# A change to a kernel

A Trainium2 kernel in Tile for eight cores. Each change is traced through the code before it is run; then its result is given, and at the end why.

## The inputs

From the reference program:

~~~python
D_MODEL = 1024
BATCH = 1
SEQ = 2048
DEPTH = 1
CHUNK = 64
MEM_LEN = 256
Q_BLOCK = 128
N_BRANCH = 4
BRANCH_W = D_MODEL // 2
N_IN_PIECES = 12
IN_COLS = N_IN_PIECES * BRANCH_W + N_BRANCH * D_MODEL
SSM_GROUP = 16
SSM_GROUPS = BRANCH_W // SSM_GROUP
SSM_STATE = 64
DT_MIN = 1e-3
DT_MAX = 1e-1
RET_HEADS = 4
RET_DK = BRANCH_W // RET_HEADS
RET_DV = BRANCH_W // RET_HEADS
DIFF_HEADS = 4
DIFF_DH = BRANCH_W // (2 * DIFF_HEADS)
DIFF_DV = 2 * DIFF_DH
MEM_HEADS = 4
MEM_DH = BRANCH_W // MEM_HEADS
ROPE_THETA = 10000.0
EPS = 1e-6
NEG_INF = -1e30
kernel_name = "hybrid_s5_retention_diffattn_memory_trunk"
~~~

The reference program's inputs, by name, type and shape, before any split over the cores:

~~~text
x: bfloat16 [1, 2048, 1024]
mem: bfloat16 [1, 256, 1024]
norm_g: bfloat16 [1, 1024]
w_in: bfloat16 [1, 1024, 10240]
ssm_lambda_re: bfloat16 [1, 32, 64]
ssm_lambda_im: bfloat16 [1, 32, 64]
ssm_log_dt: bfloat16 [1, 32]
ssm_b_re: bfloat16 [1, 32, 64, 16]
ssm_b_im: bfloat16 [1, 32, 64, 16]
ssm_c_re: bfloat16 [1, 32, 16, 64]
ssm_c_im: bfloat16 [1, 32, 16, 64]
ssm_d: bfloat16 [1, 512]
ssm_w_glu: bfloat16 [1, 512, 512]
ssm_b_glu: bfloat16 [1, 512]
diff_q_norm_g: bfloat16 [1, 64]
diff_k_norm_g: bfloat16 [1, 64]
diff_lambda_q1: bfloat16 [1, 64]
diff_lambda_k1: bfloat16 [1, 64]
diff_lambda_q2: bfloat16 [1, 64]
diff_lambda_k2: bfloat16 [1, 64]
diff_head_norm_g: bfloat16 [1, 128]
mem_norm_g: bfloat16 [1, 1024]
w_mem_kv: bfloat16 [1, 1024, 1024]
mem_q_norm_g: bfloat16 [1, 128]
mem_k_norm_g: bfloat16 [1, 128]
w_branch: bfloat16 [1, 4, 512, 1024]
b_merge: bfloat16 [1, 4, 1024]
w_out: bfloat16 [1, 1024, 1024]
~~~

## The kernel

This version passes the check below. Parts that the changes do not touch are left out, as marked.

~~~python
import contextlib
import math
import numpy as np
import ml_dtypes
import concourse.bass as bass
import concourse.tile as tile
from concourse import mybir
ACT = mybir.ActivationFunctionType
OP = mybir.AluOpType
AX = mybir.AxisListType
BF = mybir.dt.bfloat16
FH = mybir.dt.float16
F32 = mybir.dt.float32
bf16 = ml_dtypes.bfloat16
NC = 8
EPS = 1e-6
MAGIC = 12582912.0
LNEXP = "natural_log_exp_and_others"
def input_shard_spec():
    ax = ("core_a", "core_b", "hbm")
    return {
        "w_mem_kv": (None, None, ax),
        "ssm_lambda_re": (None, ax, None),
        "ssm_lambda_im": (None, ax, None),
        "ssm_log_dt": (None, ax),
        "ssm_b_re": (None, ax, None, None),
        "ssm_b_im": (None, ax, None, None),
        "ssm_c_re": (None, ax, None, None),
        "ssm_c_im": (None, ax, None, None),
        "ssm_d": (None, ax),
    }
def _tables():
    S = 2048
    pos = np.arange(S, dtype=np.float32)
    dinv = (np.float32(10000.0) ** (-np.arange(0, 64, 2, dtype=np.float32) / np.float32(64))).astype(np.float32)
    rinv = (1.0 / (np.float32(10000.0) ** np.linspace(0.0, 1.0, 64, dtype=np.float32))).astype(np.float32)
    da = (pos[:, None] * dinv[None]).astype(np.float32)
    ra = (pos[:, None] * rinv[None]).astype(np.float32)
    p = np.arange(128)
    cd = np.cos(da)[:, p % 32].T
    sd = (np.sin(da)[:, p % 32] * np.where((p % 64) < 32, -1.0, 1.0)[None]).T
    cr = np.cos(ra)[:, p % 64].T
    sr = (np.sin(ra)[:, p % 64] * np.where(p < 64, -1.0, 1.0)[None]).T
    tab = np.zeros((NC, 128, 4, 256), np.float16)
    mask = np.zeros((NC, 128, 512), np.float32)
    g64 = np.zeros((NC, 128, 1), np.float32)
    lg = np.log1p(-(2.0 ** (-5.0 - np.arange(4, dtype=np.float64))))
    for c in range(NC):
        tok = np.concatenate([64 * (8 * j + c) + np.arange(64) for j in range(4)])
        for n, t in enumerate((cd, sd, cr, sr)):
            tab[c, :, n, :] = t[:, tok].astype(np.float16)
        mask[c] = np.where(np.arange(512)[None] // 64 <= c, 0.0, -1e30)
        g64[c] = np.exp(64 * lg[c // 2])
    i = np.arange(64)
    sc = 128 ** -0.5
    rmask = np.zeros((128, 4, 128), np.float32)
    for h in range(4):
        m = np.exp(np.abs(i[:, None] - i[None]) * lg[h]) * sc
        rmask[:64, h, :64] = m
        rmask[64:, h, 64:] = m
    qdec = np.broadcast_to(np.exp((i[None] + 1.0) * lg[:, None])[None], (128, 4, 64))
    kdec = (np.exp((63.0 - np.tile(i, 2)[:, None]) * lg[None]) * sc)
    c16 = np.zeros((128, 1280), np.float16)
    c16[:, 0:128] = np.eye(128)
    c16[:, 128:256] = np.eye(128)[p ^ 32]
    c16[:, 256:384] = np.eye(128)[p ^ 64]
    c16[:, 384:448] = np.concatenate([np.eye(64), np.eye(64)])
    c16[:, 512:768] = qdec.reshape(128, 256)
    c16[:, 768:1280] = rmask.reshape(128, 512)
    cb = np.zeros((128, 512), np.float32)
    cb[:, 0:128] = 1.0
    cb[:, 128:256] = np.kron(np.eye(2), np.ones((64, 64)))
    cb[:, 256:384] = np.eye(128)
    cb[:, 384:512] = np.eye(128)[p ^ 64]
    c32 = np.zeros((128, 268), np.float32)
    c32[:, 0:4] = kdec
    c32[:, 4] = np.where(p < 64, 1.0, -1.0)
    c32[:, 8:8 + 257] = np.arange(257)[None]
    return tab, mask.astype(bf16), g64, c16, cb.astype(bf16), c32
def kernel(tc, ins, outs):
    nc = tc.nc
    ctx_ok = nc.allow_non_contiguous_dma(reason="small parameter rows")
    with ctx_ok:
        _body(tc, nc, ins, outs[0])
def _body(tc, nc, ins, out):
    _main(tc, nc, ins, out)
def _main(tc, nc, ins, out):
    V, A, G, T, SY = nc.vector, nc.scalar, nc.gpsimd, nc.tensor, nc.sync
    RG = [list(range(NC))]
    tab_n, mask_n, g64_n, c16_n, cb_n, c32_n = _tables()
    tab_d = nc.inline_tensor(tab_n, name="tab_c")
    mask_d = nc.inline_tensor(mask_n, name="mask_c")
    g64_d = nc.inline_tensor(g64_n, name="g64_c")
    c16_d = nc.inline_tensor(c16_n, name="c16_c")
    cb_d = nc.inline_tensor(cb_n, name="cb_c")
    c32_d = nc.inline_tensor(c32_n, name="c32_c")
    pools = [
        tc.sbuf_pool(name="cst", bufs=1),
        tc.sbuf_pool(name="wp", bufs=5),
        tc.sbuf_pool(name="wk", bufs=2),
        tc.sbuf_pool(name="att", bufs=2),
        tc.sbuf_pool(name="e4p", bufs=4),
        tc.sbuf_pool(name="e2p", bufs=8),
        tc.sbuf_pool(name="tmp_", bufs=2),
        tc.tile_pool(name="drp", bufs=1, space=bass.MemoryType.DRAM),
        tc.psum_pool(name="psc", bufs=2),
        tc.psum_pool(name="pps", bufs=2),
        tc.psum_pool(name="xps", bufs=2),
    ]
    cst, wp, wk, att, e4p, e2p, tmp_, drp, psc, pps, xps = [p.__enter__() for p in pools]
    def sc_tile(name="sc"):
        return psc.tile([128, 1024], F32, name=name, tag="sc")
    def ps_tile(shape=(128, 512), dt=F32, name="ps"):
        return pps.tile(list(shape), dt, name=name, tag="ps")
    def x_tile(shape=(128, 512), name="xp"):
        return xps.tile(list(shape), F32, name=name, tag="xp")
    def xs_tile(shape):
        return wk.tile(shape, BF, name="xs", tag="xs", bufs=2)
    def e4(shape, dt, name):
        return e4p.tile(list(shape), dt, name=name, tag="e4")
    def e2(shape, dt, name):
        return e2p.tile(list(shape), dt, name=name, tag="e2")
    def t2k(shape, dt, name):
        return wk.tile(list(shape), dt, name=name, tag="t2k", bufs=2)
    kall = cst.tile([128, 8, 4, 256], FH, name="kall")
    vall = cst.tile([128, 8, 2, 512], BF, name="vall")
    srx = cst.tile([128, 8, 4, 64], BF, name="srx")
    u_rd = drp.tile([8, 64, 8, 32], BF, name="u_rd")
    mall = cst.tile([128, 8, 256], FH, name="mall")
    stxd = drp.tile([8, 128, 4, 64], BF, name="stxd")
    z_rd = drp.tile([8, 64, 8, 32], BF, name="z_rd")
    upd = drp.tile([64, 8, 8, 32], BF, name="upd")
    zpd = drp.tile([64, 8, 8, 32], BF, name="zpd")
    shared = [kall[:, :, 0:2], vall[:], srx[:], u_rd[:], mall[:], stxd[:], z_rd[:], kall[:, :, 2:4]]
    cctx = tc.collective(replica_groups=RG, shared_outs=shared, sems=len(shared))
    cc = cctx.__enter__()
    def exch(n, src, pat, a2a):
        dst = shared[n]
        kw = {"rearrange": pat} if a2a else {"repeat": pat}
        inc = cc.remote_dma_broadcast_einops(dst, src, remote_sem=cc.sems[n], **kw)
        cc.wait_inc(cc.sems[n], inc, acquire=[dst])
    epsb = cst.tile([128, 1], F32, name="epsb")
    V.memset(epsb[:], EPS)
    pid = SY.partition_id()
    x_sb = e4([128, 2, 1024], BF, "x_sb")
    x_v = ins["x"][0].rearrange("(jt jj r i) d -> jt jj r i d", jt=2, jj=2, r=8)
    def xload(dst):
        for jt in range(2):
            SY.dma_start(out=dst[:, jt, :], in_=x_v[jt, :, bass.ds(pid, 1), :, :].rearrange("jj o i d -> jj (o i) d"))
    xload(x_sb)
    sqbd = e4([128, 4, 4, 128], BF, "sqbd")
    V.memset(sqbd[:].bitcast(F32), 0.0)
    vpa = cst.tile([10, 128], BF, name="vpa")
    A.dma_start(out=vpa[0:8, :], in_=ins["norm_g"].rearrange("o (k p) -> (o k) p", p=128))
    A.preload_act_table_set(LNEXP)
    c16 = cst.tile([128, 1280], FH, name="c16")
    A.dma_start(out=c16[:], in_=c16_d[:, :])
    cb = cst.tile([128, 512], BF, name="cb")
    A.dma_start(out=cb[:], in_=cb_d[:, :])
    dup2 = lambda ap: ap.unsqueeze(1).to_broadcast([1, 2, 64])
    G.dma_start(out=vpa[8:9].rearrange("o (n p) -> o n p", n=2), in_=dup2(ins["diff_k_norm_g"][:, :]))
    G.dma_start(out=vpa[9:10].rearrange("o (n p) -> o n p", n=2), in_=dup2(ins["diff_q_norm_g"][:, :]))
    ssp = _ssm_loads(nc, ins, cst)
    vpb = cst.tile([64, 128], BF, name="vpb")
    vrows = {"g": 0, "kg": 8, "qg": 9}
    nrow = 10
    def vload(key, ap, rows):
        nonlocal nrow
        SY.dma_start(out=vpb[nrow - 10:nrow - 10 + rows], in_=ap)
        vrows[key] = nrow
        nrow += rows
    def vloads():
        vload("mg", ins["mem_norm_g"].rearrange("o (k p) -> (o k) p", p=128), 8)
        vload("hng", ins["diff_head_norm_g"][:, :], 1)
        vload("mqg", ins["mem_q_norm_g"][:, :], 1)
        vload("mkg", ins["mem_k_norm_g"][:, :], 1)
        vload("bmg", ins["b_merge"].rearrange("o n (k p) -> (o n k) p", p=128), 32)
        vload("bgl", ins["ssm_b_glu"].rearrange("o (k p) -> (o k) p", p=128), 4)
# ... lines 179 to 189 left out
    def wload(src, after=None):
        t = wp.tile([128, 8, 512], BF, name="w", tag="w")
        d = SY.dma_start(out=t[:], in_=src)
        if after is not None:
            tc.add_manual_dep(d.ins, after.name, mybir.DependencyInfo(mybir.DependencyClass.Sync, mybir.DependencyReason.DATA),
                              reason="the exchange goes first")
        return t
    def wblk(b, after=None):
        return wload(w_in[:, :, b * 512:(b + 1) * 512], after)
    w_k = wblk(7)
    tab = cst.tile([128, 4, 256], FH, name="tab")
    SY.dma_start(out=tab[:], in_=tab_d[bass.ds(pid, 1), :, :, :].rearrange("o p n t -> p (o n) t"))
    c32 = cst.tile([128, 268], F32, name="c32")
    SY.dma_start(out=c32[:], in_=c32_d[:, :])
    w_v = wblk(8)
    w_u = wblk(0)
    w_q = wblk(6)
    mask = cst.tile([128, 512], BF, name="mask")
    SY.dma_start(out=mask[:], in_=mask_d[bass.ds(pid, 1), :, :].rearrange("o p t -> p (o t)"))
    mem_sb = e4([128, 2, 1024], BF, "mem_sb")
    SY.dma_start(out=mem_sb[:], in_=ins["mem"][0].rearrange("(t p) d -> p t d", p=128))
    lv = xs_tile([128, 4, 64])
    for n, key in enumerate(("diff_lambda_q1", "diff_lambda_k1", "diff_lambda_q2", "diff_lambda_k2")):
        SY.dma_start(out=lv[:, n, :], in_=ins[key][0:1, :].to_broadcast([128, 64]))
    vloads()
    qbd = cst.tile([128, 4, 4, 128], FH, name="qbd")
    V.memset(qbd[:], 0.0)
    Gp = cst.tile([128, 4, 16, 16], BF, name="Gp")
    V.memset(Gp[:], 0.0)
    BBp = cst.tile([128, 4, 15, 16], BF, name="BBp")
    V.memset(BBp[:], 0.0)
    def rsqrt(dst, src, scale):
        A.activation(dst, src, ACT.Ln, bias=epsb[:], scale=scale)
        return A.activation(dst, dst, ACT.Exp, scale=-0.5)
    def rsqrt_small(dst, src, scale, n):
        I32 = mybir.dt.int32
        xe = cst.tile([128, n], F32, name="nwx")
        a = cst.tile([128, n], F32, name="nwa")
        V.tensor_scalar(xe[:], src, scale, EPS, OP.mult, OP.add)
        V.tensor_scalar(dst.bitcast(I32), xe[:].bitcast(I32), -0.5, 1597463007.0, OP.mult, OP.add)
        for _ in range(3):
            V.tensor_tensor(a[:], dst, dst, OP.mult)
            V.scalar_tensor_tensor(a[:], a[:], -0.5, xe[:], OP.mult, OP.mult)
            V.scalar_tensor_tensor(dst, a[:], 1.5, dst, OP.add, OP.mult)
    vpT = cst.tile([128, 64], F32, name="vpT")
    def vcol(key, n=0):
        return vpT[:, vrows[key] + n:vrows[key] + n + 1]
    pwm = ps_tile(name="pwm")
    zer = Gp[:].rearrange("p a b c -> p (a b c)")
    def warm(n):
        for _ in range(n):
            T.matmul(pwm[:], zer[:, 0:128], zer[:, 0:512], start=True, stop=True)
    warm(13)
    def norm_stat(src, nm):
        ss = cst.tile([128, 2], F32, name=nm + "ss")
        rr = cst.tile([128, 2], F32, name=nm + "rr")
        junk = t2k([128, 1024], BF, "junk")
        A.activation(junk[:], src[:, 0, :], ACT.Square, accum_out=ss[:, 0:1])
        junk = t2k([128, 1024], BF, "junk")
        V.tensor_tensor_reduce(junk[:], src[:, 1, :], src[:, 1, :], 1.0, 0.0, OP.mult, OP.add, ss[:, 1:2])
        rsqrt(rr[:], ss[:], 1.0 / 1024)
        return rr
    def norm_T(src, rr, gkey, hT, jt):
        xn = t2k([128, 1024], FH, "xn")
        V.tensor_scalar(xn[:], src[:, jt, :], rr[:, jt:jt + 1], None, OP.mult)
        pt = ps_tile((128, 8, 128), FH, name="pt")
        for k in range(8):
            T.transpose(pt[:, k, :], xn[:, k * 128:(k + 1) * 128], id16)
        sl = slice(jt * 128, (jt + 1) * 128)
        r = vrows[gkey]
        V.tensor_tensor(hT[:, 0:5, sl], pt[:, 0:5, :], vpT[:, r:r + 5].unsqueeze(2).to_broadcast([128, 5, 128]), OP.mult)
        for k in range(5, 8):
            A.activation(hT[:, k, sl], pt[:, k, :], ACT.Copy, scale=vcol(gkey, k))
    hT = cst.tile([128, 8, 256], FH, name="hT")
# ... lines 264 to 267 left out
    for jt in range(2):
        norm_T(x_sb, rr, "g", hT, jt)
        warm(2)
    def proj_c(w, c, dst):
        for k in range(8):
            mm = T.matmul(dst, w[:, k, c * 128:(c + 1) * 128], hT[:, k, :], start=(k == 0), stop=(k == 7))
        return mm.ins
    b2 = lambda ap: ap.unsqueeze(1).to_broadcast([128, 2, 256])
    v2_ = lambda ap: ap.rearrange("p (h t) -> p h t", h=2)
    def s1(name, dt=FH, shape=(128, 512)):
        return wk.tile(list(shape), dt, name=name, tag="s1", bufs=6)
    def rope_raw(src):
        raw = s1("raw")
        A.activation(raw[:], src, ACT.Copy)
        return raw
    def rope_rot(raw, perm, ta, tb):
        rot = ps_tile(name="rot")
        T.matmul(rot[:], perm, raw[:], start=True, stop=True)
        t1, t2 = s1("t1"), s1("t2")
        V.tensor_tensor(v2_(t1[:]), v2_(raw[:]), b2(ta), OP.mult)
        V.tensor_tensor(v2_(t2[:]), v2_(rot[:]), b2(tb), OP.mult)
        return t1, t2
    def proj_tok(w, d, jt):
        pt = ps_tile(name="pv_")
        for k in range(8):
            T.matmul(pt[:], hT[:, k, jt * 128:(jt + 1) * 128], w[:, k, :], start=(k == 0), stop=(k == 7))
        A.activation(d[:, jt, :], pt[:], ACT.Copy)
    kq16 = cst.tile([128, 2], FH, name="kq16")
    V.tensor_copy(kq16[:], vpT[:, 8:10])
    gsw = cst.tile([128, 2], F32, name="gsw")
    def gain_tab(n, mul, name):
        a = cst.tile([128, 256], FH, name=name + "A")
        b = cst.tile([128, 256], FH, name=name + "B")
        V.tensor_scalar(a[:], tab[:, 0, :], vpT[:, 8 + n:9 + n], mul, OP.mult, OP.mult)
        V.tensor_scalar(b[:], tab[:, 1, :], gsw[:, n:n + 1], mul, OP.mult, OP.mult)
        return a, b
# ... lines 304 to 306 left out
    def sadv(n):
        for _ in range(n if "q" in last else 0):
            with tc.high_priority(offset=-10000):
                try:
                    next(sgen)
                except StopIteration as e:
                    if e.value is not None:
                        ssm.update(e.value)
# ... lines 315 to 320 left out
    def kcols(c):
        return ps_k[:, c * 256:(c + 1) * 256]
    def k_sq(hp):
        sl = slice(512 * hp, 512 * hp + 512)
        A.activation(sqk[:, sl], ps_k[:, sl], ACT.Square)
        return rope_raw(ps_k[:, sl])
    def k_rot(hp, raw):
        sl = slice(512 * hp, 512 * hp + 512)
        T.matmul(msk[:, sl], bones, sqk[:, sl], start=True, stop=True)
        t1, t2 = rope_rot(raw, perm32, kA[:], kB[:])
        rl = wk.tile([128, 512], F32, name="rkl", tag="f32")
        A.activation(rl[:], msk[:, sl], ACT.Ln, bias=epsb[:], scale=1.0 / 64)
        A.activation(rk_[:, sl], rl[:], ACT.Exp, scale=-0.5)
        V.tensor_tensor(t1[:], t1[:], t2[:], OP.add)
        last["k"] = V.tensor_tensor(kf[:, 2 * hp:2 * hp + 2, :].rearrange("p h t -> p (h t)"), t1[:], rk_[:, sl], OP.mult).ins
    early = tc.manual_schedule(engines={mybir.EngineType.DVE})
    early.__enter__()
    proj_c(w_k, 0, kcols(0))
# ... lines 339 to 354 left out
    wmkv = e2([128, 8, 128], BF, "wmkv")
    SY.dma_start(out=wmkv[:], in_=ins["w_mem_kv"][0].rearrange("(k p) c -> p k c", p=128))
    g64 = cst.tile([128, 1], F32, name="g64")
    SY.dma_start(out=g64[:], in_=g64_d[bass.ds(pid, 1), :, :].rearrange("o p t -> p (o t)"))
    exch(1, vf[:], "R p j t -> S p R j t", False)
    ps_u = sc_tile("ps_u")
# ... lines 361 to 371 left out
    def q_sq(hp):
        hs = slice(2 * hp, 2 * hp + 2)
        raw = rope_raw(ps_q[:, 512 * hp:512 * hp + 512])
        for m in range(2):
            s = slice(64 * m, 64 * m + 64)
            A.activation(sqbd[s, hs, :, s], psq[s, hs], ACT.Square)
        return raw
    def q_rot(hp, raw):
        hs = slice(2 * hp, 2 * hp + 2)
        t1, t2 = rope_rot(raw, perm32, qA[:], qB[:])
        for m in range(2):
            s = slice(64 * m, 64 * m + 64)
            V.tensor_tensor(qbd[s, hs, :, s], t1[s].rearrange("p (h j i) -> p h j i", h=2, j=4),
                            t2[s].rearrange("p (h j i) -> p h j i", h=2, j=4), OP.add)
# ... lines 386 to 394 left out
    rq = cst.tile([128, 16], F32, name="rq")
    rqn = cst.tile([128, 16], F32, name="rqn")
    def q_fin():
        q_rot(1, raw1)
        pst = ps_tile((128, 16), name="pst")
        for h in range(4):
            for j in range(4):
                T.matmul(pst[:, h * 4 + j:h * 4 + j + 1], sqbd[:, h, j, :], cb[:, 0:1], start=True, stop=True)
        last["q"] = rsqrt(rq[:], pst[:], 1.0 / 64)
        V.tensor_scalar(rqn[:], rq[:], -1.0, None, OP.mult)
    sgn = cst.tile([128, 1], F32, name="sgn")
    hn4 = cst.tile([128, 1], F32, name="hn4")
    bm2 = cst.tile([128, 32], F32, name="bm2")
    bg2 = cst.tile([128, 4], F32, name="bg2")
    def lam_params():
        lsum = cst.tile([128, 2], F32, name="lsum")
        lj = wk.tile([128, 64], F32, name="lj", tag="s1", bufs=6)
        for n in range(2):
            V.tensor_tensor_reduce(lj[:], lv[:, 2 * n, :], lv[:, 2 * n + 1, :], 1.0, 0.0, OP.mult, OP.add, lsum[:, n:n + 1])
        A.activation(lsum[:], lsum[:], ACT.Exp)
        V.memset(sgn[0:64, :], 1.0)
        V.scalar_tensor_tensor(sgn[64:128, :], lsum[64:128, 1:2], -0.2, lsum[64:128, 0:1], OP.add, OP.subtract)
    def late_params():
        pv = ps_tile((128, 64), BF, name="pv")
        T.transpose(pv[:, 0:nrow - 10], vpb[0:nrow - 10, :], idb[0:nrow - 10, 0:nrow - 10])
        V.tensor_copy(vpT[:, 10:nrow], pv[:, 0:nrow - 10])
        V.tensor_scalar(hn4[:], vcol("hng"), 0.4, None, OP.mult)
        V.tensor_scalar(bm2[:], vpT[:, vrows["bmg"]:vrows["bmg"] + 32], 0.5, None, OP.mult)
        V.tensor_scalar(bg2[:], vpT[:, vrows["bgl"]:vrows["bgl"] + 4], 0.5, None, OP.mult)
    R = {}
    def proj_hp(w, hp):
        p = ps_tile((128, 2, 256), name="pp")
        for cc_ in range(2):
            proj_c(w, 2 * hp + cc_, p[:, cc_, :])
        return p[:].rearrange("p a t -> p (a t)")
    gs = {n: cst.tile([128, 1024], BF, name="gs_" + n) for n in "abcm"}
    merged = cst.tile([128, 8, 256], BF, name="merged")
# ... lines 432 to 449 left out
    def merge_gate(n):
        tm = tmp_.tile([128, 8, 256], BF, name="tm", tag="tm")
# ... lines 452 to 464 left out
    def wbranch(n):
        w = wp.tile([128, 8, 512], BF, name="wb", tag="w")
        wv = w[:].rearrange("p a b -> p (a b)").rearrange("p (c d) -> p c d", c=4)
        SY.dma_start(out=wv, in_=ins["w_branch"][0, n].rearrange("(c p) d -> p c d", p=128))
        return wv
    def branch(n, key, first):
        wv = wbranch(n)
        for d2 in range(4):
# ... lines 473 to 478 left out
            xlast[0] = mm.ins
            dst = merged[:, 2 * d2:2 * d2 + 2, :]
            tmv = tms[n][:, 2 * d2:2 * d2 + 2, :]
            with drain():
                if first:
                    V.scalar_tensor_tensor(dst, tmv, 1.0, pb[:], OP.add, OP.mult)
                else:
                    tmp = xs_tile([128, 2, 256])
                    V.scalar_tensor_tensor(tmp[:], tmv, 1.0, pb[:], OP.add, OP.mult)
                    V.tensor_tensor(dst, dst, tmp[:], OP.add)
            yield
    def xgen():
        yield from gate(11, "m")
        yield from gate(5, "b")
        yield from gate(1, "a")
        yield from gate(9, "c")
        yield "end"
        yield from merge_gate(3)
        yield from merge_gate(1)
        yield from branch(3, "m", True)
        yield from merge_gate(0)
        yield from branch(1, "b", False)
        yield from merge_gate(2)
        yield from branch(0, "a", False)
    R, ret, mqs = {}, {}, {}
    def heads():
# ... lines 505 to 507 left out
        f2 = lambda t, hp: t[:, 2 * hp:2 * hp + 2, :].rearrange("p h t -> p (h t)")
        def rot_to(dst, hp, raw):
            t1, t2 = rope_rot(raw, perm64, tab[:, 2, :], tab[:, 3, :])
            V.tensor_tensor(f2(dst, hp), t1[:], t2[:], OP.add)
        raw0 = rope_raw(proj_hp(w_rk, 0))
        yield
# ... lines 514 to 531 left out
        for jt in range(2):
# ... lines 533 to 540 left out
        mkv = cst.tile([128, 256], FH, name="mkv")
# ... lines 542 to 548 left out
        def mq_half(hp):
            p = proj_hp(w, hp)
            A.activation(sqm[:, hp * 512:(hp + 1) * 512], p, ACT.Square)
            A.activation(f2(mq, hp), p, ACT.Copy)
        def states(jj, jt):
            j = 2 * jt + jj
            pst = ps_tile((128, 4, 128), name="pst")
            for h in range(4):
                T.matmul(pst[:, h, :], ks[64 * jj:64 * jj + 64, jt, h, :], rv[64 * jj:64 * jj + 64, jt, h * 128:(h + 1) * 128],
                         start=True, stop=True)
            A.activation(ssb[:, :, j, :], pst[:].rearrange("p h (d v) -> p (h d) v", d=2), ACT.Copy)
# ... lines 560 to 567 left out
        yield
        yield from ssm_u()
        w = wblk(2)
        rqf = e2([128, 4, 256], FH, "rqf")
        R.update(rkf=rkf, rv=rv, rqf=rqf)
# ... lines 573 to 579 left out
        rmq = cst.tile([128, 8], F32, name="rmq")
        rmqn = cst.tile([128, 8], F32, name="rmqn")
# ... lines 582 to 590 left out
    def lnsq(dsts, pms):
        f = A.activation(dsts[1], pms[1][:], ACT.Ln, bias=epsb[:], scale=1.0 / 128).ins
        with tc.issue_after(f):
            A.activation(dsts[0], pms[0][:], ACT.Ln, bias=epsb[:], scale=1.0 / 128)
    def mem_att():
        mq, rmq, rmqn = mqs["mq"], mqs["rmq"], mqs["rmqn"]
        gqk = cst.tile([128, 1], F32, name="gqk")
# ... lines 598 to 600 left out
        rmk = wk.tile([128, 1024], F32, name="rmk", tag="f32")
# ... lines 602 to 618 left out
        def first(h):
# ... lines 620 to 623 left out
            mx = att.tile([128, 2], F32, name="mmx", tag="mmx")
            V.tensor_reduce(mx[:], pS[:], AX.X, OP.max)
            nm = att.tile([128, 2], F32, name="mnm", tag="mnm")
            V.tensor_tensor(nm[:], mx[:], rmqn[:, 2 * h:2 * h + 2], OP.mult)
            P = att.tile([128, 2, 256], FH, name="mP", tag="mP")
            l = att.tile([128, 2], F32, name="ml", tag="ml")
# ... lines 630 to 633 left out
        def second(h, P, l):
            rl = att.tile([128, 2], F32, name="mrl", tag="mrl")
            V.reciprocal(rl[:], l[:])
            pT = ps_tile((128, 2, 2, 128), name="pT")
            for jt in range(2):
                D = att.tile([128, 128], FH, name="mD", tag="mD")
                G.tensor_scalar(D[:], id16, rl[:, jt:jt + 1], None, OP.mult)
                for mt in range(2):
                    T.matmul(pT[:, mt, jt, :], P[:, jt, mt * 128:(mt + 1) * 128], D[:], start=True, stop=True)
            PT = att.tile([128, 2, 256], FH, name="mPT", tag="mPT")
            A.activation(PT[:].rearrange("p m t -> p (m t)"), pT[:].rearrange("p m j t -> p (m j t)"), ACT.Copy)
            return PT
        def third(h, PT):
            pom = ps_tile((128, 256), name="pom")
            for mt in range(2):
                T.matmul(pom[:], mvt[:, h * 2 + mt, :], PT[:, mt, :], start=(mt == 0), stop=(mt == 1))
            g = gs["m"][:, h * 256:(h + 1) * 256]
            V.scalar_tensor_tensor(g, pom[:], 0.5, g, OP.mult, OP.mult)
        P, PT = {}, {}
# ... lines 653 to 676 left out
    def ret_intra():
# ... lines 678 to 682 left out
        for jt in range(2):
            pr = ps_tile((128, 4, 128), name="pr")
            for h in range(4):
                s = slice(jt * 128, jt * 128 + 128)
                T.matmul(pr[:, h, :], rkf[:, h, s], rqf[:, h, s], start=True, stop=True)
            V.tensor_tensor(smk[:, :, jt, :], pr[:], rmask, OP.mult)
        ret.update(rqd=rqd, smk=smk)
        yield
    def head_norm(sqs, obs, gv, mul):
        ro = wk.tile([128, 2, 512], F32, name="rob", tag="f32")
        pms = [ps_tile(name="pmo") for _ in range(2)]
        for hp in range(2):
            T.matmul(pms[hp][:], onesb, sqs[hp][:], start=True, stop=True)
        lnsq([ro[:, 0], ro[:, 1]], pms)
        A.activation(ro[:], ro[:], ACT.Exp, scale=-0.5)
        for hp in range(2):
            tt = s1("ttb", BF)
            V.scalar_tensor_tensor(tt[:], obs[hp], mul, ro[:, hp, :], OP.mult, OP.mult)
            V.tensor_tensor(gv[hp], tt[:], gv[hp], OP.mult)
    def ret_out():
        rqd, smk, stp, rv = ret["rqd"], ret["smk"], ret["stp"], R["rv"]
        sqs, obs = [], []
        for hp in range(2):
            pso = ps_tile(name="pso")
            for hh in range(2):
                h = 2 * hp + hh
                for jt in range(2):
                    o0 = hh * 256 + jt * 128
                    T.matmul(pso[:, o0:o0 + 128], rv[:, jt, h * 128:(h + 1) * 128], smk[:, h, jt, :],
                             start=True, stop=False, skip_group_check=True)
                    for jj in range(2):
                        j = 2 * jt + jj
                        T.matmul(pso[:, o0 + jj * 64:o0 + jj * 64 + 64], stp[:, h, j, :], rqd[:, h, j, :],
                                 start=False, stop=True, skip_group_check=True)
            sq = s1("sqb", BF)
# ... lines 718 to 727 left out
    def glu():
# ... lines 729 to 731 left out
        wg = wp.tile([128, 8, 512], BF, name="wg", tag="w")
        SY.dma_start(out=wg[:, 0:4, :], in_=ins["ssm_w_glu"][0].rearrange("(k p) c -> p k c", p=128))
        for _ in range(5):
            yield
# ... lines 736 to 751 left out
    U_t = cst.tile([128, 4, 8, 32], BF, name="U")
    def ssm_u():
        U = U_t
        u_r = e4([64, 8, 8, 32], BF, "u_r")
        G.dma_start(out=u_r[:].rearrange("p r s b -> p r (s b)"), in_=u_rd[:].rearrange("r p s b -> p r (s b)"))
        yield
        u_p = e4([64, 8, 8, 32], BF, "u_p")
        V.tensor_copy(u_p[:].rearrange("p s r b -> p r s b"), u_r[:])
        G.dma_start(out=upd[:], in_=u_p[:])
        for g in range(4):
            G.dma_start(out=U[:, g].rearrange("p r b -> p (r b)"),
                        in_=upd[16 * g:16 * g + 16].rearrange("c s r b -> s c (r b)"))
        yield
    def ssm_run():
        sadv(99)
        z_s = e4([64, 8, 8, 32], BF, "z_s")
        yield from _ssm_run(tc, nc, ssm, U_t, zpd, z_s, cst, wk, ps_tile, e2, e4)
        exch(6, z_s[:], "R p S s b -> S R p s b", True)
    def turns(*gens):
        gens = list(gens)
        while gens:
            for g in list(gens):
                try:
                    next(g)
                except StopIteration:
                    gens.remove(g)
                    continue
                yield
    def ygen():
        yield from heads()
        yield from ret_intra()
        yield from ret_scan()
        yield from turns(mem_att(), ssm_run())
        yield from turns(ret_out(), glu())
    yg, xg = ygen(), xgen()
    st = {"x": 0.0, "n": 0}
    def need(flag):
        while flag not in done:
            next(yg)
    marks = []
    xlast = [None]
    xat = [None]
    def xnext(at):
        xat[0] = marks[at]
        return next(xg, "end")
    @contextlib.contextmanager
    def fill():
        with tc.high_priority(offset=-20000), tc.issue_after(xat[0]), tc.issue_after(xlast[0]):
            yield
    @contextlib.contextmanager
    def drain():
        with tc.high_priority(offset=2000):
            yield
    def adv(n):
        for _ in range(n):
            next(yg, None)
            sadv(1)
            st["n"] += 1
            if xlast[0] is None:
                xlast[0] = last["p"]
            if st["n"] > 8 and st["x"] != "end":
                st["x"] = xnext(-1)
    oc = e2([128, 4, 256], BF, "oc")
    def att_a(h, j):
        idx = h * 4 + j
        ng = j + 1
        tiles = []
        for t0 in range(0, ng, 2):
            S = sc_tile("S")
            tiles.append((S, min(2, ng - t0)))
            for gg in range(min(2, ng - t0)):
                g_ = t0 + gg
                mark = T.matmul(S[:, gg * 512:(gg + 1) * 512], qbd[:, h, j, :], kall[:, :, h, g_ * 64:(g_ + 1) * 64], start=True, stop=True).ins
        marks.append(mark)
        mx = att.tile([128, 4], F32, name="mx", tag="mx")
        nmx = 0
        for ti, (S, n) in enumerate(tiles):
            end = ti == len(tiles) - 1
            nplain = n - 1 if end else n
            if nplain:
                V.tensor_reduce(mx[:, nmx:nmx + 1], S[:, 0:nplain * 512], AX.X, OP.max)
                nmx += 1
            if end:
                sl = S[:, (n - 1) * 512:n * 512]
                V.tensor_tensor_reduce(sl, sl, mask[:], 1.0, -3e38, OP.add, OP.max, mx[:, nmx:nmx + 1])
                nmx += 1
        nm = att.tile([128, 1], F32, name="nm", tag="nm")
        if nmx == 1:
            V.tensor_scalar(nm[:], mx[:, 0:1], rqn[:, idx:idx + 1], None, OP.mult)
        else:
            if nmx == 3:
                V.tensor_tensor(mx[:, 0:1], mx[:, 0:1], mx[:, 2:3], OP.max)
            V.tensor_scalar(nm[:], mx[:, 0:1], mx[:, 1:2], rqn[:, idx:idx + 1], OP.max, OP.mult)
        return tiles, nm
    def att_e(h, j, tiles, nm):
        idx = h * 4 + j
        P = att.tile([128, 2, 8, 128], FH, name="P", tag="P")
        l = att.tile([128, 2], F32, name="l", tag="l")
        for ti, (S, n) in enumerate(tiles):
            A.activation(P[:, ti].rearrange("p r (g i) -> p g r i", g=2)[:, 0:n], S[:, 0:n * 512].rearrange("p (g r i) -> p g r i", g=n, r=8), ACT.Exp, bias=nm[:],
                         scale=rq[:, idx:idx + 1], accum_out=l[:, ti:ti + 1])
        return P, l, len(tiles)
    def att_r(h, j, P, l, ntile):
        if ntile == 2:
            V.tensor_tensor(l[:, 0:1], l[:, 0:1], l[:, 1:2], OP.add)
        rl = att.tile([128, 1], F32, name="rl", tag="rl")
        V.reciprocal(rl[:], l[:, 0:1])
        Rm = att.tile([128, 64], FH, name="Rm", tag="Rm")
        G.tensor_scalar(Rm[:], id2, rl[:], sgn[:], OP.mult, OP.mult)
        return Rm
    def att_b(h, j, P, Rm):
        idx = h * 4 + j
        AT = att.tile([128, 2, 8, 64], FH, name="AT", tag="AT")
        for jt in range(j // 2 + 1):
            n = min(128, 64 * (j + 1 - 2 * jt))
            pT = ps_tile((128, 8, 64), name="pTa")
            for r in range(8):
                T.matmul(pT[0:n, r, :], P[:, jt, r, 0:n], Rm[:], start=True, stop=True)
            if (idx + jt) % 3 == 0:
                V.tensor_copy(AT[0:n, jt], pT[0:n])
            else:
                A.activation(AT[0:n, jt], pT[0:n], ACT.Copy)
        return AT
    def att_c(h, j, AT):
        po = ps_tile((128, 64), name="po")
        nj = j // 2 + 1
        for jt in range(nj):
            n = min(128, 64 * (j + 1 - 2 * jt))
            for r in range(8):
                T.matmul(po[:], vall[0:n, r, jt, h * 128:(h + 1) * 128], AT[0:n, jt, r, :],
                         start=(jt == 0 and r == 0), stop=(jt == nj - 1 and r == 7))
        A.activation(oc[:, h, j * 64:(j + 1) * 64], po[:], ACT.Copy)
    fin = {}
    def fin_loads():
        fin["wc"] = wbranch(2)
        fin["wo"] = [wload(ins["w_out"][0].rearrange("(k p) e -> p k e", p=128)[:, :, e * 512:(e + 1) * 512]) for e in range(2)]
        fin["x"] = e4([128, 2, 1024], BF, "x_r")
        xload(fin["x"])
    def c_norm():
        ocf = oc[:].rearrange("p h t -> p (h t)")
        sl = [slice(512 * hp, 512 * hp + 512) for hp in range(2)]
        sqs = []
        for hp in range(2):
            sq = s1("sqc", BF)
            A.activation(sq[:], ocf[:, sl[hp]], ACT.Square)
            sqs.append(sq)
        head_norm(sqs, [oc[:, 2 * hp:2 * hp + 2, :].rearrange("p h t -> p (h t)") for hp in range(2)],
                  [gs["c"][:, sl[hp]] for hp in range(2)], hn4[:])
    out_v = out[0].rearrange("(jt jj r i) d -> jt jj r i d", jt=2, jj=2, r=8)
    def finish(jt, send):
        sl = slice(jt * 128, (jt + 1) * 128)
        wc, wo, x_r = fin["wc"], fin["wo"], fin["x"]
        gv = gs["c"][:].rearrange("p (h t) -> p h t", h=4)
        for d4 in range(2):
            pb = x_tile((128, 4, 128))
            for dd in range(4):
                d = 4 * d4 + dd
                for c in range(4):
                    T.matmul(pb[:, dd, :], wc[:, c, d * 128:(d + 1) * 128], gv[:, c, sl], start=(c == 0), stop=(c == 3))
            dst = merged[:, 4 * d4:4 * d4 + 4, sl]
            tmp = xs_tile([128, 4, 128])
            V.scalar_tensor_tensor(tmp[:], tms[2][:, 4 * d4:4 * d4 + 4, sl], 1.0, pb[:], OP.add, OP.mult)
            V.tensor_tensor(dst, dst, tmp[:], OP.add)
        ob = e2([128, 1024], BF, "ob")
        for e in range(2):
            es = slice(e * 512, (e + 1) * 512)
            po = x_tile()
            for k in range(8):
                T.matmul(po[:], merged[:, k, sl], wo[e][:, k, :], start=(k == 0), stop=(k == 7))
            V.scalar_tensor_tensor(ob[:, es], po[:], 0.5, x_r[:, jt, es], OP.mult, OP.add)
            send(jt, e, ob[:, es])
    def sender(col, bufs, b0):
        def send(jt, e, src):
            e0, e = e, b0 + e
            inc = col.remote_dma_broadcast_einops(bufs[e], src, remote_sem=col.sems[e], repeat="R p d -> S p R d")
            col.wait_inc(col.sems[e], inc, acquire=[bufs[e]])
            for jj in range(2):
                SY.dma_start(out=out_v[jt, jj][:, :, e0 * 512:(e0 + 1) * 512].rearrange("r i d -> i r d"),
                             in_=bufs[e][64 * jj:64 * jj + 64])
        return send
    steps = [(h, j) for j in (3, 2, 1, 0) for h in range(4)]
    adv(1)
    q_fin()
    adv(1)
    prev = None
    for i, (h, j) in enumerate(steps):
        if prev is not None:
            Rm = att_r(prev[0], prev[1], *prev[2])
        tiles, nm = att_a(h, j)
        adv(1)
        P = att_e(h, j, tiles, nm)
        if prev is not None:
            AT = att_b(prev[0], prev[1], prev[2][0], Rm)
        adv(1)
        if prev is not None:
            att_c(prev[0], prev[1], AT)
        adv(1)
        if i == 0:
            lam_params()
        prev = (h, j, P)
    Rm = att_r(prev[0], prev[1], *prev[2])
    adv(1)
    AT = att_b(prev[0], prev[1], prev[2][0], Rm)
    adv(1)
    att_c(prev[0], prev[1], AT)
    c_norm()
    adv(1)
    for _ in yg:
        pass
    cctx.__exit__(None, None, None)
    n = 0
    while xnext(min(4 + n // 2, 15)) is None:
        n += 1
    fin_loads()
    kb = kall[:].rearrange("p r h t -> p (r h t)").bitcast(BF).rearrange("p (e r d) -> p e r d", e=2, r=8)
    land = [wp.tile([128, 8, 512], BF, name="land", tag="w") for e in range(2)]
    bufs = [t[:] for t in land] + [kb[:, e] for e in range(2)]
    with tc.collective(replica_groups=RG, shared_outs=bufs, sems=4) as c1:
        finish(1, sender(c1, bufs, 0))
        finish(0, sender(c1, bufs, 2))
    for p in reversed(pools):
        p.__exit__(None, None, None)
def _ssm_loads(nc, ins, cst):
    G = nc.gpsimd
    lp = cst.tile([12, 128], BF, name="lp")
    dup = lambda ap: ap.unsqueeze(1).to_broadcast([4, 2, 64])
    G.dma_start(out=lp[0:4].rearrange("g (n p) -> g n p", n=2), in_=dup(ins["ssm_lambda_re"][0]))
    G.dma_start(out=lp[4:8].rearrange("g (n p) -> g n p", n=2), in_=dup(ins["ssm_lambda_im"][0]))
    dv = ins["ssm_d"].rearrange("o (g h) -> (o g) h", h=16)
    G.dma_start(out=lp[8:12].rearrange("g (s h) -> g s h", s=8), in_=dv.unsqueeze(1).to_broadcast([4, 8, 16]))
    cp = cst.tile([64, 128], BF, name="cp")
    G.dma_start(out=cp[:, 0:64], in_=ins["ssm_c_re"][0].rearrange("g h p -> (g h) p"))
    G.dma_start(out=cp[:, 64:128], in_=ins["ssm_c_im"][0].rearrange("g h p -> (g h) p"))
    bb = cst.tile([128, 4, 16], BF, name="bb")
    G.dma_start(out=bb[0:64], in_=ins["ssm_b_re"][0].rearrange("g p h -> p g h"))
    G.dma_start(out=bb[64:128], in_=ins["ssm_b_im"][0].rearrange("g p h -> p g h"))
    ldt = cst.tile([128, 4], BF, name="ldt")
    G.dma_start(out=ldt[:], in_=ins["ssm_log_dt"][0:1, :].to_broadcast([128, 4]))
    return lp, cp, bb, ldt
def _ssm_build(tc, nc, ssp, cst, wk, ps_tile, c32, idb, perm64b, Gp, BBp, last):
    V, A, G, T, SY = nc.vector, nc.scalar, nc.gpsimd, nc.tensor, nc.sync
    lp, cp, bb, ldt = ssp
    pl = ps_tile((128, 12), BF, name="pl")
    T.transpose(pl[:], lp[:], idb[0:12, 0:12])
    lT = cst.tile([128, 12], F32, name="lT")
    V.tensor_copy(lT[:], pl[:])
    f2 = lambda ap: ap.rearrange("p g h -> p (g h)")
    pc = ps_tile((128, 2, 64), BF, name="pc")
    T.transpose(pc[:, 0, :], cp[:], idb[0:64, 0:64])
    T.transpose(pc[0:64, 1, :], cp[:, 64:128], idb[0:64, 0:64])
    T.transpose(pc[64:128, 1, :], cp[:, 0:64], idb[0:64, 0:64])
    pbb = ps_tile((128, 64), name="pbb")
    T.matmul(pbb[:], perm64b, f2(bb[:]), start=True, stop=True)
    sg = c32[:, 4:5]
    c1 = cst.tile([128, 4, 16], F32, name="c1")
    c2 = cst.tile([128, 4, 16], F32, name="c2")
    bs = cst.tile([128, 4, 16], F32, name="bs")
    V.tensor_scalar(f2(c1[:]), pc[:, 0, :], sg, None, OP.mult)
    V.tensor_scalar(f2(c2[:]), pc[:, 1, :], -1.0, None, OP.mult)
    V.tensor_copy(f2(bs[:]), pbb[:])
    def t4(name):
        return cst.tile([128, 4], F32, name=name)
    hpi = cst.tile([128, 1], F32, name="hpi")
    V.memset(hpi[:], math.pi / 2)
    lr, dt, ld, th = t4("lr"), t4("dt"), t4("ld"), t4("th")
    V.tensor_scalar(lr[:], lT[:, 0:4], -1e-4, None, OP.min)
    li = lT[:, 4:8]
    with tc.issue_after(last["q"].ins):
        A.activation(dt[:], ldt[:], ACT.Exp)
    yield
    V.tensor_tensor(th[:], li, dt[:], OP.mult)
    V.tensor_tensor(ld[:], lr[:], dt[:], OP.mult)
    frac1, frac8, tmp = t4("frac1"), t4("frac8"), t4("tmp4")
    def frac_small(dst, src, mul):
        V.tensor_scalar(dst, src, mul, None, OP.mult)
        V.tensor_scalar(tmp[:], dst, MAGIC, MAGIC, OP.add, OP.subtract)
        V.tensor_tensor(dst, dst, tmp[:], OP.subtract)
    frac_small(frac1[:], th[:], 1.0 / (2 * math.pi))
    frac_small(frac8[:], frac1[:], 8.0)
    yield
    kk = c32[:, 8:8 + 257]
    ar = cst.tile([128, 4, 9], F32, name="ar")
    ai = cst.tile([128, 4, 9], F32, name="ai")
    mg = cst.tile([128, 4, 9], F32, name="mgp")
    Ct = cst.tile([128, 4, 257], BF, name="Ct")
    Dt = cst.tile([128, 4, 257], BF, name="Dt")
    ph = wk.tile([128, 4, 257], F32, name="ph", tag="f32")
    rd = wk.tile([128, 4, 257], F32, name="rd", tag="f32")
    f3 = lambda ap: ap.rearrange("p g k -> p (g k)")
    phs = cst.tile([128, 4, 9], F32, name="phs")
    rds = cst.tile([128, 4, 9], F32, name="rds")
    rcs = cst.tile([128, 4, 9], F32, name="rcs")
    for g in range(4):
        A.activation(mg[:, g, :], kk[:, 0:9], ACT.Exp, scale=ld[:, g:g + 1])
        V.tensor_scalar(phs[:, g, :], kk[:, 0:9], frac1[:, g:g + 1], None, OP.mult)
    for g in range(4):
        V.tensor_scalar(ph[:, g, :], kk, frac8[:, g:g + 1], None, OP.mult)
    yield
    V.tensor_scalar(f3(rd[:]), f3(ph[:]), MAGIC, MAGIC, OP.add, OP.subtract)
    V.tensor_scalar(f3(rds[:]), f3(phs[:]), MAGIC, MAGIC, OP.add, OP.subtract)
    G.tensor_tensor(f3(rd[:]), f3(ph[:]), f3(rd[:]), OP.subtract)
    V.tensor_tensor(f3(rds[:]), f3(phs[:]), f3(rds[:]), OP.subtract)
    yield
    V.scalar_tensor_tensor(f3(rcs[:]), f3(rds[:]), -1.0, f3(rds[:]), OP.mult, OP.max)
    V.scalar_tensor_tensor(f3(ph[:]), f3(rd[:]), -1.0, f3(rd[:]), OP.mult, OP.max)
    first = A.activation(f3(Ct[:]), f3(ph[:]), ACT.Sin, scale=-2 * math.pi, bias=hpi[:]).ins
    with tc.issue_after(first):
        A.activation(f3(ai[:]), f3(rds[:]), ACT.Sin, scale=2 * math.pi)
        A.activation(f3(Dt[:]), f3(rd[:]), ACT.Sin, scale=2 * math.pi)
        A.activation(f3(ar[:]), f3(rcs[:]), ACT.Sin, scale=-2 * math.pi, bias=hpi[:])
    yield
    V.tensor_tensor(f3(ai[:]), f3(ai[:]), f3(mg[:]), OP.mult)
    V.tensor_tensor(f3(ar[:]), f3(ar[:]), f3(mg[:]), OP.mult)
    V.tensor_scalar(f3(Dt[:]), f3(Dt[:]), sg, None, OP.mult)
    yield
    nr, den, fr, fi, t_, u_ = t4("nr"), t4("den"), t4("fr"), t4("fi"), t4("t_"), t4("u_")
    ni = ai[:, :, 1]
    V.tensor_scalar(nr[:], ar[:, :, 1], -1.0, None, OP.add)
    V.tensor_tensor(den[:], lr[:], lr[:], OP.mult)
    V.tensor_tensor(t_[:], li, li, OP.mult)
    V.tensor_tensor(fr[:], nr[:], lr[:], OP.mult)
    V.tensor_tensor(den[:], den[:], t_[:], OP.add)
    V.tensor_tensor(u_[:], ni, li, OP.mult)
    V.reciprocal(den[:], den[:])
    yield
    V.tensor_tensor(fi[:], ni, lr[:], OP.mult)
    V.tensor_tensor(fr[:], fr[:], u_[:], OP.add)
    V.tensor_tensor(t_[:], nr[:], li, OP.mult)
    V.tensor_tensor(fr[:], fr[:], den[:], OP.mult)
    V.tensor_tensor(fi[:], fi[:], t_[:], OP.subtract)
    V.tensor_tensor(fi[:], fi[:], den[:], OP.mult)
    V.tensor_scalar(fi[:], fi[:], sg, None, OP.mult)
    yield
    bc = lambda ap: ap.unsqueeze(2).to_broadcast([128, 4, 16])
    B1 = cst.tile([128, 4, 16], F32, name="B1")
    B1s = cst.tile([128, 4, 16], F32, name="B1s")
    tb = cst.tile([128, 4, 16], F32, name="tbb")
    tb2 = cst.tile([128, 4, 16], F32, name="tbb2")
    V.tensor_tensor(B1[:], bb[:], bc(fr[:]), OP.mult)
    V.tensor_tensor(B1s[:], bs[:], bc(fr[:]), OP.mult)
    V.tensor_tensor(tb[:], bs[:], bc(fi[:]), OP.mult)
    V.tensor_tensor(tb2[:], bb[:], bc(fi[:]), OP.mult)
    V.tensor_tensor(B1[:], B1[:], tb[:], OP.subtract)
    V.tensor_tensor(B1s[:], B1s[:], tb2[:], OP.add)
    V.tensor_copy(BBp[:, :, 7, :], B1[:])
    V.tensor_scalar(f2(B1s[:]), f2(B1s[:]), sg, -1.0, OP.mult, OP.mult)
    yield
    WT = cst.tile([128, 4, 8, 16], BF, name="WT")
    for g in range(4):
        tg1 = wk.tile([128, 9, 16], F32, name="tg1", tag="s1", bufs=6)
        tg2 = wk.tile([128, 9, 16], F32, name="tg2", tag="s1", bufs=6)
        tg3 = wk.tile([128, 9, 16], F32, name="tg3", tag="s1", bufs=6)
        arb = ar[:, g, :].unsqueeze(2).to_broadcast([128, 9, 16])
        aib = ai[:, g, :].unsqueeze(2).to_broadcast([128, 9, 16])
        V.tensor_tensor(tg1[:], arb, c1[:, g, :].unsqueeze(1).to_broadcast([128, 9, 16]), OP.mult)
        V.tensor_tensor(tg2[:], aib, c2[:, g, :].unsqueeze(1).to_broadcast([128, 9, 16]), OP.mult)
        V.tensor_tensor(tg3[:, 0:8], arb[:, 0:8], B1[:, g, :].unsqueeze(1).to_broadcast([128, 8, 16]), OP.mult)
        V.tensor_tensor(Gp[:, g, 7:16, :], tg1[:], tg2[:], OP.add)
        tg4 = wk.tile([128, 9, 16], F32, name="tg4", tag="s1", bufs=6)
        V.tensor_tensor(tg4[:, 0:8], aib[:, 0:8], B1s[:, g, :].unsqueeze(1).to_broadcast([128, 8, 16]), OP.mult)
        V.tensor_tensor(WT[:, g, ::-1, :], tg3[:, 0:8], tg4[:, 0:8], OP.add)
        yield
    Wm = cst.tile([128, 4, 2, 128], BF, name="Wm")
    Tm = cst.tile([128, 4, 128], BF, name="Tm")
    Vs = cst.tile([128, 4, 128], BF, name="Vs")
    pw = ps_tile((128, 4, 128), BF, name="pw")
    for g in range(4):
        T.transpose(pw[:, g, :], WT[:, g].rearrange("p s h -> p (s h)"), idb)
    V.tensor_copy(Wm[:, :, 0, :], pw[:])
    A.copy(Wm[:, :, 1, 0:64], pw[:, :, 64:128])
    V.tensor_copy(Wm[:, :, 1, 64:128], pw[:, :, 0:64])
    A.copy(Vs[0:64].rearrange("p g (r h) -> p g r h", h=16), Gp[64:128, :, 8:16, :])
# ... lines 1124 to 1134 left out
def _ssm_run(tc, nc, ssm, U, zpd, z_s, cst, wk, ps_tile, e2, e4):
    V, A, G, T = nc.vector, nc.scalar, nc.gpsimd, nc.tensor
# ... lines 1137 to 1140 left out
    ys = wk.tile([128, 4, 256], F32, name="ysb", tag="f32")
    def first(g):
# ... lines 1143 to 1145 left out
        r1 = wk.tile([128, 256], F32, name="r1", tag="s1", bufs=6)
        r2 = wk.tile([128, 256], F32, name="r2", tag="s1", bufs=6)
# ... lines 1148 to 1150 left out
        Z = wk.tile([128, 256], F32, name="Z", tag="s1", bufs=6)
        V.memset(Z[:, 0:1], 0.0)
        V.tensor_tensor_scan(Z[:, 1:256], mg[:, g, 8:9].to_broadcast([128, 255]), r1[:, 0:255], 0.0, OP.mult, OP.add)
        X1 = wk.tile([128, 256], BF, name="X1", tag="s1", bufs=6)
        X2 = wk.tile([128, 256], BF, name="X2", tag="s1", bufs=6)
# ... lines 1156 to 1158 left out
    def second(g, X1, X2):
        py = ps_tile((128, 256), name="py")
        byr = lambda t: t[:].rearrange("p (j r b) -> p r j b", j=4, r=8)
        T.matmul(py[:], Tm[:, g, :], U[:, g].rearrange("p r b -> p (r b)"), start=True, stop=False)
        T.matmul(py[:], Gp[:, g, 8:16, :], byr(X1), start=False, stop=False)
        T.matmul(py[:], Vs[:, g, :], byr(X2), start=False, stop=True)
        V.scalar_tensor_tensor(ys[:, g], U[:, g].rearrange("p r b -> p (r b)"), ssm["dT"][:, 8 + g:9 + g], py[:], OP.mult, OP.add)
# ... lines 1166 to 1182 left out
~~~

## The check

Each version is built for the chip and then run in the instruction-level simulator with its race detector on. The run must end, and the outputs must be finite and agree with the reference within bounds. A version can fail by a data race, a semaphore race, a deadlock, NaN or inf, wrong values, a read of memory that it has not written, or a refusal by the build. The simulator fills memory that was never written with NaN and refuses most reads of bytes that still belong to an earlier tile. Tile gives a tile its slot at its first write; tiles of one tag take their slots in the order in which the code first writes them, while other ready work may be reordered; a deadlock over slots is found when the kernel is built. The race detector takes semaphore waits and drains, with what follows from them, as order. Queue order serves between TensorE's matmuls and transposes, except in the row-tile case below; on another engine it does not order a compute instruction's write after an earlier compute instruction's read, whatever the distance. It also counts as data races, when nothing orders them, two engines on one PSUM bank and 32-partition quadrant, reads included; two matmuls from different row tiles of one tiling mode into one bank and quadrant; and two Pool instructions in which different Q7 cores both read or both write the same 16 partitions, the cores being counted from each operand's start partition. A wait on an engine's compute instruction covers its earlier compute instructions. Most reads of SBUF or PSUM bytes last written under another tensor's name are refused, padding included.

## Change 1, to the kernel above

~~~diff
--- before.py
+++ after.py
@@ -5,6 +5,7 @@
 import concourse.bass as bass
 import concourse.tile as tile
 from concourse import mybir
+from concourse.libnrt import ArmIdentity, get_dma_mask_from_physical
 ACT = mybir.ActivationFunctionType
 OP = mybir.AluOpType
 AX = mybir.AxisListType
@@ -920,14 +921,30 @@
                 T.matmul(po[:], merged[:, k, sl], wo[e][:, k, :], start=(k == 0), stop=(k == 7))
             V.scalar_tensor_tensor(ob[:, es], po[:], 0.5, x_r[:, jt, es], OP.mult, OP.add)
             send(jt, e, ob[:, es])
+    route = {}
+    for k in range(128):
+        one = ArmIdentity(k, n=128)
+        route[one.logical] = one.pa
+    def mask_of(src, dst):
+        return get_dma_mask_from_physical(src.phys, dst.phys)
     def sender(col, bufs, b0):
         def send(jt, e, src):
-            e0, e = e, b0 + e
-            inc = col.remote_dma_broadcast_einops(bufs[e], src, remote_sem=col.sems[e], repeat="R p d -> S p R d")
-            col.wait_inc(col.sems[e], inc, acquire=[bufs[e]])
+            dst, sem = bufs[b0 + e], col.sems[b0 + e]
+            for arm in tc.SwitchCoreId([mybir.EngineType.Pool], n=128):
+                me = arm.logical % 8
+                chip = [route[arm.logical - me + r] for r in range(8)]
+                if me == 0:
+                    if e == 0 and b0 == 0:
+                        col.wait_entry_barrier(synchronizes=[dst])
+                    col.wait_inc(sem, sum(bin(mask_of(c, chip[0])).count("1") for c in chip[1:]), acquire=[dst])
+                else:
+                    col.remote_dma(dst[:, me], src, remote_sem=sem, pid=chip[0].pnc, routing_id=chip[0].rid,
+                                   dma_engine_mask=mask_of(arm.pa, chip[0]))
+            es = slice(e * 512, (e + 1) * 512)
             for jj in range(2):
-                SY.dma_start(out=out_v[jt, jj][:, :, e0 * 512:(e0 + 1) * 512].rearrange("r i d -> i r d"),
-                             in_=bufs[e][64 * jj:64 * jj + 64])
+                ov = out_v[jt, jj][:, :, es].rearrange("r i d -> i r d")
+                SY.dma_start(out=ov[:, 0], in_=src[64 * jj:64 * jj + 64])
+                SY.dma_start(out=ov[:, 1:8], in_=dst[64 * jj:64 * jj + 64, 1:8])
         return send
     steps = [(h, j) for j in (3, 2, 1, 0) for h in range(4)]
     adv(1)
~~~

### Trace

1. The hunks, in order.
- The import adds `ArmIdentity` and `get_dma_mask_from_physical`; no memory is touched.
- `route` maps 128 logical core numbers to physical identities, and `mask_of` gives a DMA engine mask for a source and a destination. Both are build-time Python.
- `sender` drops the `remote_dma_broadcast_einops` and the `wait_inc` that every core ran. It adds a `SwitchCoreId` on Pool with 128 arms. Arms with `me == 0` wait. The other arms send `src` to `dst[:, me]` of `chip[0]`. It touches `bufs[0..3]` (two `land` tiles under tag "w", two halves of `kall`) and `c1.sems[0..3]`.
- The output stores become two per `jj`: `ov[:, 0]` from `src`, and `ov[:, 1:8]` from `dst[..., 1:8]`, both on SY and both outside the switch.

2. Are the identities right? For logical core 13, `me = 13 % 8 = 5`, and `arm.logical - me = 8`, so `chip = route[8..15]` and `chip[0]` is logical 8. For logical 0, `chip = route[0..7]`. For logical 127, `me = 7` and the base is 120. All lookups lie in 0..127, provided that the identities cover every logical number, as the loop over 128 intends. The index arithmetic closes on `route[one.logical] = one.pa`.

3. Shapes. `land` is [128, 8, 512] BF, so `dst[:, me]` is [128, 512]. `src` is `ob[:, es]`, [128, 512] BF. The `kall` view has 8·4·256 = 8192 two-byte elements per partition, split as e=2, r=8, d=512, so `kb[:, e]` is also [128, 8, 512]. The remote write matches in size and dtype. No new tile is allocated, so space does not change.

4. Store shapes. `out_v[jt, jj]` is r, i, d with r=8, i=64, d=1024. The slice `es` gives 512 columns, and the rearrange gives `ov` as [64, 8, 512]. `ov[:, 0]` is [64, 512] and takes `src[64*jj:64*jj+64]`, [64, 512]. `ov[:, 1:8]` is [64, 7, 512] and takes `dst[64*jj:64*jj+64, 1:8]`, [64, 7, 512]. The two stores cover disjoint r, so they need no order between them.

5. Which buffer and semaphore serve each call? `finish(1, sender(c1, bufs, 0))` uses indices 0 and 1, and `finish(0, sender(c1, bufs, 2))` uses 2 and 3. Each semaphore thus serves one exchange. On the receiver the wait is for the sum over seven sources of the popcount of `mask_of(c, chip[0])`. Each sender passes `mask_of(arm.pa, chip[0])`, the same function of the same pair. The Trainium skill's DMA page says that SWDGE posts one increment from each of 16 engines, and does not say how a masked remote DMA counts. The count written is at least self-consistent, and each semaphore is met only by its own seven senders. No sharing between exchanges is visible.

6. Entry order. The receiver's arm calls `col.wait_entry_barrier(synchronizes=[dst])`, once, for e=0 and b0=0. The sending arms call no barrier in printed text. Could core 3 write core 0's `land` while core 0 still reads an earlier "w" tile there? That depends on whether `remote_dma` waits for readiness itself, as the broadcast form had to do without any printed barrier. The printed lines do not settle this, so it stays a possible race, not a certain one.

7. Source lifetime. `ob` is read by the remote send on Pool and by the SY store. Its tile comes from "e2" with eight slots, and only two `ob` are made. Both accesses are named operands, so the release of the slot covers them. The two readers do not conflict. This closes on `ob = e2([128, 1024], BF, "ob")` being written by `V.scalar_tensor_tensor` before `send`.

8. Who writes `dst[..., 1:8]` before the store reads it? On core 0: seven senders with me=1..7 write `dst[:, 1]` to `dst[:, 7]`, and `col.wait_inc(..., acquire=[dst])` precedes the SY store. Row 0 is unwritten, and the slice `1:8` skips it; `ov[:, 0]` comes from `src`. Core 0 is whole.

9. The same trip on core 3. The arm has me=3, so it takes the `else` branch: `col.remote_dma(dst[:, me], src, ..., pid=chip[0].pnc, ...)`. The destination address is named as `dst[:, 3]`, but the bytes land on core 0. Nobody sends to core 3, since every sender names `chip[0]`. Core 3 executes no `wait_inc` and no local write of `dst`. Then, outside the switch, `SY.dma_start(out=ov[:, 1:8], in_=dst[64 * jj:64 * jj + 64, 1:8])` runs on core 3 as well, since no line limits it to `me == 0`.

10. What do those bytes hold on core 3? For b0=0, e=0, `dst` is `land[0]`, a new tile from `wp` under tag "w" with five slots. The tag served `w_k`, `w_v`, `w_u`, `w_q`, and later `wg` and `wb` tiles, and three fresh loads in `fin_loads`. With more than five tiles first written under the tag, `land[0]` takes a reused slot. Its bytes were last written locally as an earlier weight tile. No write under `land` occurs on core 3. Most reads of SBUF bytes last written under another tensor's name are refused. The build can still give the slot; the runtime bytes are the trouble.

11. Do the later exchanges differ? For indices 2 and 3, `dst` is a view of `kall`, filled earlier by the K exchange and `exch(7, ...)` under its own name. Those bytes are finite and readable, so core 3 would only store stale K data into its `out`. Indices 0 and 1 are met first.

12. Might the cores 1..7 be harmless because only core 0's output counts? The stores look written for that: on core 3 `ov[:, 0]` receives core 3's own tokens at core 0's place, which is wrong there. Which core's output is compared is not printed. The read in step 10 happens whether or not its result is compared, so this does not remove it. Only a `shared_outs` entry that itself marks the bytes as written on every core would, and no printed line does that.

13. Neighbours. The removed broadcast brought data and a wait to every core; with it went the only writer of `dst` on cores 1..7. The Pool switch itself adds one arm's work per core and four switches in all; cores 1..7 wait for no data. No hang follows from these lines.

14. Weighing. The shapes, routing and counts hold together on core 0. The fault that follows on every schedule is that seven cores store `land` rows which nobody sent them, from a reused "w" slot. The missing barrier on the senders is only possible, and wrong values on the other cores would come after the refused read. The forecast is a refusal of the read of `land[0]` on a core other than the first; the remaining doubt is whether the collective marks its shared buffers as written.

Verdict before the run: it reads memory that it has not written, or goes out of bounds (chance of passing: 32 in 100).

### Result

The version read memory that it had not written, or went out of bounds.

~~~text
concourse.bass_interp.WorkerFailure: Worker process crashed during simulation: 3 (exit code 1), 4 (exit code 1), 6 (exit code 1), 7 (exit code 1), 8 (exit code 1)
Worker 3 raised RuntimeError: Attempt to read data for sbuf tensor land_2801 (id: 403) accessed memory that's potentially conflicting with
- w_2702 (line 192, id: 393)
~~~

## Trying a fix

Steps 9 and 10 found this fault: worker 3 reads `land_2801` where line 192's `w_2702` last wrote, because `ov[:, 1:8]` is stored on every core. The patch runs the stores only in the receiving arm; Pool, the switch's sole engine, must issue them.

~~~diff
--- before.py
+++ after.py
@@ -938,12 +938,12 @@
                         col.wait_entry_barrier(synchronizes=[dst])
                     col.wait_inc(sem, sum(bin(mask_of(c, chip[0])).count("1") for c in chip[1:]), acquire=[dst])
+                    es = slice(e * 512, (e + 1) * 512)
+                    for jj in range(2):
+                        ov = out_v[jt, jj][:, :, es].rearrange("r i d -> i r d")
+                        G.dma_start(out=ov[:, 0], in_=src[64 * jj:64 * jj + 64])
+                        G.dma_start(out=ov[:, 1:8], in_=dst[64 * jj:64 * jj + 64, 1:8])
                 else:
                     col.remote_dma(dst[:, me], src, remote_sem=sem, pid=chip[0].pnc, routing_id=chip[0].rid,
                                    dma_engine_mask=mask_of(arm.pa, chip[0]))
-            es = slice(e * 512, (e + 1) * 512)
-            for jj in range(2):
-                ov = out_v[jt, jj][:, :, es].rearrange("r i d -> i r d")
-                SY.dma_start(out=ov[:, 0], in_=src[64 * jj:64 * jj + 64])
-                SY.dma_start(out=ov[:, 1:8], in_=dst[64 * jj:64 * jj + 64, 1:8])
         return send
     steps = [(h, j) for j in (3, 2, 1, 0) for h in range(4)]
~~~

Only the core with `me == 0` now reads `dst`, inside the arm whose own count it waits for, so rows 1 to 7 have arrived. The seven senders read only `ob`. Risks: the check may compare the output of a sending core, the popcount total may not match what a masked send adds, and Pool now waits in its queue for the arrivals. The first is the heaviest; a pass is somewhat more likely than not. Chance of passing: 62 in 100.

The patched version passed the check.

The run confirms that storing only in the receiving arm removes the refused read; nothing was run on a chip. That is a cure: seven cores of each eight no longer store rows that nobody sent. They now write no output here, and the pass suggests that theirs is not compared. The stores leave the SY queue for Pool's. "Pool, the switch's sole engine, must issue them" is too strong: adding SP to the switch's list was another way, untried.

## Why change 1 failed

The rule is the checker's: most reads of bytes last written under another tensor's name are refused. Before the change the `repeat=` broadcast filled `land` on every core, and each core's stores waited for that. After it, `wait_inc` is announced in core 0's arm alone; the join pads the count on the others, so their stores proceed with no bytes landed. On a chip no such rule stops the failing store: it would write stale weights into the outputs of those seven cores, which the pass suggests are not compared (not run).

The trace in hindsight. The forecast was right. Steps 9 and 10 decided it and hold. Recounts hold: seven senders, four switches, 8·4·256 = 8192, three loads in `fin_loads`, and at least 12 printed "w" tiles for five slots before `land`.

Steps 1 and 13 are loose about waiting: `wait_inc` executes nothing in its arm and only declares that the count will come. In the failing version the stores after the join wait for the largest count over the arms, on cores 1 to 7 too, where the join's padding meets it without any data.

Step 11's "`exch(7, ...)`" and "the K exchange" rest on left-out lines: only `exch(1, ...)` and `exch(6, ...)` are printed. The patched version does not show whether stale K rows are readable, since it reads `dst` on core 0 alone. Step 6's "as the broadcast form had to do" is a guess; the patched version keeps the sending arms as they were, and its run reported no race there. The failing result settles the doubt of steps 12 and 14: the `shared_outs` entry did not mark the bytes as written.

To carry over. When an all-core exchange becomes a gather to one core, check each later read of the landing buffer on the cores that receive nothing: if such a core still runs it, as it does when the read stays outside the switch, ask who last wrote those bytes, under which tensor's name.
